# A change to a kernel

A Trainium2 kernel in raw Bass. Each change is traced through the code before it is run; then its result is given, and at the end why.

## The inputs

From the reference program:

~~~python
D_MODEL = 1024
BATCH = 1
SEQ = 256
DEPTH = 2
N_MIXERS = 3
D_PLE = 256
NORM_EPS = 1e-6
Q_BLOCK = 128
NEG_INF = -1e30
MLA_HEADS = 16
MLA_Q_RANK = 384
MLA_KV_RANK = 256
MLA_NOPE = 64
MLA_ROPE = 32
MLA_V = 64
ROPE_THETA = 10000.0
DIL_PATTERNS = ((128, 1), (512, 4), (2048, 16))
DIL_GROUPS = len(DIL_PATTERNS)
DIL_HEADS = 16
DIL_HEAD_DIM = 64
REL_BUCKETS = 32
REL_MAX_DIST = 2048
FOX_HEADS = 16
FOX_HEAD_DIM = 64
D_FF = -(-8 * D_MODEL // (3 * 256)) * 256
GRID_W = 64
CTX_LEN = 256
EPS = 1e-6
NEG_INF_2 = -1e30
DA_HEADS = 4
DA_HEAD_DIM = 64
DA_QK_WIDTH = DA_HEADS * 2 * DA_HEAD_DIM
DA_V_WIDTH = DA_HEADS * 2 * DA_HEAD_DIM
ROPE_AXIS = DA_HEAD_DIM // 2
ROPE_HALF = ROPE_AXIS // 2
SG_CHUNK = 128
SG_GROUPS = 4
SG_WIDTH = 512
SG_GROUP_DIM = SG_WIDTH // SG_GROUPS
NA_HEADS = 8
NA_HEAD_DIM = 64
NA_WIDTH = NA_HEADS * NA_HEAD_DIM
NA_ROWS_MAX = 8
NA_COLS = 16
N_BRANCH = 3
BRANCH_WIDTH = 512
OFF_KA = 0
OFF_VA = OFF_KA + DA_QK_WIDTH
OFF_KC = OFF_VA + DA_V_WIDTH
def setup_inputs(seed=0):
    out = dict(first_inputs(seed))
    for name, value in second_inputs(seed + 1).items():
        if name != "x":
            out[name + "_2"] = value
    return out
def setup_inputs(seed=0):
    import zlib
    import numpy as np
    out = dict(_drawn_inputs(seed))
    spreads = {}
    factors = {'b_ada_2': 4.078,
     'g_norm_mix_2': 8.0,
     'g_norm_ffn_2': 8.0,
     'da_lambda_2': 8.0,
     'da_subln_g_2': 8.0,
     'sg_ln_g_2': 8.0,
     'sg_ln_b_2': 8.0,
     'sg_b_2': 8.0,
     'na_rpb_2': 8.0,
     'moe_b_group_2': 8.0,
     'moe_b_router_2': 8.0,
     'g_final_2': 2.823}
    for name, (base, spread) in spreads.items():
        noise = np.random.default_rng([zlib.crc32(name.encode()), seed]).standard_normal(out[name].shape)
        drawn = base * np.exp(spread * noise) if base else spread * noise
        out[name] = jnp.asarray(drawn.astype(out[name].dtype))
    for name, factor in factors.items():
        out[name] = (out[name] * factor).astype(out[name].dtype)
    return out
~~~

## The kernel

This version passes the check below. Parts that the changes do not touch are left out, as marked.

~~~python
import math
from contextlib import ExitStack
import numpy as np
import concourse.bass as bass
from concourse import mybir
F32 = mybir.dt.float32
F32R = mybir.dt.float32r
I32 = mybir.dt.int32
U32 = mybir.dt.uint32
ALU = mybir.AluOpType
ACT = mybir.ActivationFunctionType
X = mybir.AxisListType.X
P = 128
D = 1024
# ... lines 15 to 49 left out
C_IDENT, C_FLIP, C_CAUSAL, C_NAMASK, C_UPPER = 0, 128, 256, 512, 576
C_COS, C_SIN, C_INV, C_EIDX, C_OIDX, C_SEL, C_END = 704, 832, 960, 976, 1008, 1024, 1280
V_NG0, V_NG2, V_QN, V_KVN, V_MIX, V_FFN, V_COND, V_SGB, V_END = 0, 16, 32, 35, 37, 53, 69, 85, 93
def constants():
# ... lines 54 to 66 left out
    inv = (np.float32(10000.0) ** (-np.arange(half, dtype=np.float32) / np.float32(half))).astype(np.float32)
    t = np.arange(SEQ)
    ar = (t // GRID_W).astype(np.float32)[:, None] * inv
    ac = (t % GRID_W).astype(np.float32)[:, None] * inv
# ... lines 71 to 75 left out
    c[:, C_INV:C_INV + half] = inv
# ... lines 77 to 108 left out
def build_program(nc, I, out):
    ctx = ExitStack()
    with ctx:
        def sb(name, cols, dt=F32, rows=P):
            return ctx.enter_context(nc.sbuf_tensor(name, [rows, cols], dt))
        def sb_twin(name, cols):
            base = -(-nc.sbuf_base // 32) * 32
            t = sb(name, cols)
            return t, nc.alloc_sbuf_tensor_at(name + "_r", [P, cols], F32R, offset=base)
# ... lines 118 to 126 left out
        C = sb("constants", C_END)
        V = sb("vectors", V_END)
        hs = sb("scaled_rows", 2 * D)
        brow = sb("broadcast_row", D)
        small = sb("small", 256)
# ... lines 132 to 141 left out
        ps = [pair[i // 2][:, i % 2 * BANK:(i % 2 + 1) * BANK] for i in range(8)]
# ... lines 143 to 153 left out
        ident = C[:, C_IDENT:C_IDENT + P]
# ... lines 155 to 171 left out
        def ar(a, n):
            return A[:, a:a + n]
# ... lines 174 to 220 left out
        na_out, na_out_used = sem("na_out_ready"), sem("na_out_used")
        inverse_ready, inverse_turned, inverse_copied = (sem("inverse_" + n) for n in ("ready", "turned", "copied"))
# ... lines 223 to 386 left out
        KAT, QAT, KCT, QCT, VA, VC, U, VV, YC = (2048 * n for n in range(9))
# ... lines 388 to 390 left out
        BRANCH = (YA, U, YC)
        XL = QCT
        SG_W = YC + 1024
# ... lines 394 to 397 left out
        router_w = brow[:, 512:512 + 36 * KD]
# ... lines 399 to 428 left out
        def mla_units():
# ... lines 430 to 433 left out
            for h in range(MLA_H):
                for t in range(LT):
                    n = (t + 1) * P
                    maps = [[(0, n, qT[0:MLA_DK, h, t * P:(t + 1) * P], kT[0:MLA_DK, h, 0:n],
                              ident, causal[:, 2 * P - n:2 * P])]]
# ... lines 439 to 457 left out
            if t:
                a = (j % 2 * 2 + m) * 768
                return GT[:, a:a + 768]
            return GT[:, 3072 + m * 384:3456 + m * 384] if j % 2 == 0 else XT[:, 2304 + m * 384:2688 + m * 384]
        def dil_pT(i):
            t, m = PAIR_UNITS[i]
            a = m * 768 if t else 1536 + m * 384
            return XT[:, a:a + (768 if t else 384)]
        def dil_stat(j, i):
            t, m = PAIR_UNITS[i]
            return j % 2 * 4 + 2 * t + m
        qaT = ar(QAT, 2048).rearrange("p (h t) -> p h t", h=4)
        kaT = ar(KAT, 2048).rearrange("p (h t) -> p h t", h=4)
        qcT = ar(QCT, 2048).rearrange("p (h t) -> p h t", h=4)
        kcT = ar(KCT, 2048).rearrange("p (h t) -> p h t", h=4)
        va = ar(VA, 2048).rearrange("p (t h e) -> p t h e", t=4, h=4)
        vc = ar(VC, 2048).rearrange("p (t h e) -> p t h e", t=4, h=8)
        def diff_units(layer):
            units = []
            for h in range(4):
                for t in range(all_tiles[layer]):
                    k0 = 0 if t < LT else LT * P
                    n = MAX_TILES * P - k0
                    maps = [[(m * BANK, n, qaT[64 * m:64 * m + 64, h, t * P:(t + 1) * P],
                              kaT[64 * m:64 * m + 64, h, k0:], None, None)] for m in range(2)]
                    values = [va[:, k, h, :] for k in range(k0 // P, MAX_TILES)]
                    units.append(Unit(maps, n, 1.0, values, P,
                                      ar(YA + t * 512, 512)[:, h * P:(h + 1) * P], kind="diff", head=h, tile=t))
            return place(units, False)
        def na_steps(layer):
            return [(j, t) for j in range(NA_H // 2) for t in range(all_tiles[layer])]
        def na_before(layer):
            return sum(len(na_steps(i)) for i in range(layer))
        def na_keys(t):
            return (0, 4) if t < LT else (LT, 2)
        def na_bias(k, m):
            a = k % 4 * 2 * BANK + m * BANK
            return GT[:, a:a + BANK]
        def na_probs(n, m):
            a = n % 2 * 2 * BANK + m * BANK
            return Y[:, a:a + BANK]
        def na_pT(n, m):
            a = 2048 + n % 2 * 2 * BANK + m * BANK
# ... lines 501 to 508 stand in the diff
            return max(len(unit.values) for unit in units) > BANK // P
        def turned_probs(units, u):
            return pair[2] if wide(units) else ps[4 + u % 2]
        def held(units):
            return 4 if all(len(unit.maps) == 1 and unit.n_keys <= BANK for unit in units) else 2
        def stat(units, u, m=0):
            return u % 8 if held(units) == 4 else 2 * (u % 4) + m
        def place(units, first):
            n = held(units)
            for u, unit in enumerate(units):
                unit.scores = ps[u % 4] if n == 4 else pair[u % 2]
                a = (2048 if first else 0) + u % n * (2048 // n)
                unit.probs = Y[:, a:a + 2048 // n]
                unit.pT = XT[:, u % 2 * 768:u % 2 * 768 + 768] if first else Y[:, 2048 + u % 2 * 768:2816 + u % 2 * 768]
            return units
        def counted(engine, value):
            if not isinstance(value, int):
                value = engine.snap(value)
                engine.wait_ge(const_in, 48)
            return value
        block = ctx.enter_context(nc.Block())
        @block.sync
        def _(sp):
            seen = Tally()
            freed = []
            layer_now, expert_chunk = [0], [0]
            def take_slot(c):
                if prev[c] is not None and (slots[c] < RING or prev[c] >= expert_chunk[0]):
                    sp.wait_ge(*freed[prev[c]])
                    return
                if slots[c] in (4, 5, 6, 7):
                    sp.wait_ge(arena_free, layer_now[0] + 1)
                elif slots[c] in (8, 9):
                    sp.wait_ge(*last_high[layer_now[0]][slots[c] - 8])
                elif slots[c] in (12, 13):
                    sp.wait_ge(route_x, 2 * sum(all_tiles[:layer_now[0] + 1]))
                elif slots[c] >= 10:
                    sp.wait_ge(logits_ready, sum(all_tiles[:layer_now[0] + 1]))
            def stream(g, n):
                col, width = g.chunks[n]
                for i, (k0, kn) in enumerate(g.groups):
                    c = len(freed)
                    take_slot(c)
# ... lines 552 to 666 left out
        def _(pe):
# ... lines 668 to 811 left out
            def transposes(srcs, m=P):
                bank = tr_bank()
                for n, src in enumerate(srcs):
                    last = nc.tensor.transpose(bank[0:m, n * P:(n + 1) * P], src, ident)
# ... lines 816 to 846 left out
            def attention(units):
                base = {s.name: made.now(s) for s in (s_ready, pT_ready, o_ready)}
# ... lines 849 to 851 left out
                def scores(u):
                    unit = units[u]
                    if u >= n_held:
                        pe.wait_ge(exp_ready, base[s_ready.name] + u - n_held + 1)
# ... lines 856 to 863 left out
                def values(u):
                    unit = units[u]
                    pe.wait_ge(pTs_ready, base[pT_ready.name] + u + 1)
                    if u >= 2:
                        pe.wait_ge(o_used, base[o_ready.name] + u - 1)
# ... lines 869 to 874 left out
                def turn_probs(u):
                    unit = units[u]
                    pe.wait_ge(exp_ready, base[s_ready.name] + u + 1)
                    if unit.kind == "diff":
                        pe.wait_ge(p_ready, seen.next(p_ready))
                    places = 1 if wide(units) else 2
                    if u >= places:
                        pe.wait_ge(pTs_ready, base[pT_ready.name] + u - places + 1)
                    for k in range(len(unit.values)):
                        last = nc.tensor.transpose(turned_probs(units, u)[:, k * P:(k + 1) * P],
                                                   unit.probs[:, k * P:(k + 1) * P], ident)
                    last.then_inc(pT_ready, 1)
                    made.next(pT_ready)
                ahead = n_held
                for u in range(ahead):
                    scores(u)
                for u in range(len(units)):
                    if u + ahead < len(units):
                        scores(u + ahead)
                    first = wide(units) or units[u].kind == "diff"
                    if u >= 1 and first:
                        values(u - 1)
                    turn_probs(u)
                    if u >= 1 and not first:
                        values(u - 1)
                values(len(units) - 1)
                pe.wait_ge(o_used, made.now(o_ready))
            def neighbourhood(layer):
                steps, base = na_steps(layer), na_before(layer)
                inv = seen.now(inverse_ready)
                def scores(n):
                    j, t = steps[n]
                    k0, nk = na_keys(t)
                    if n >= 2:
                        done = na_max if steps[n - 2][1] < LT else na_exp
                        pe.wait_ge(done, 2 * (base + n - 2) + 2)
                    for m in range(2):
                        last = nc.tensor.matmul(ps[n % 2 * 2 + m][:, 0:nk * P],
                                                qcT[64 * m:64 * m + 64, j, t * P:(t + 1) * P],
                                                kcT[64 * m:64 * m + 64, j, k0 * P:(k0 + nk) * P], start=True, stop=True)
                    last.then_inc(na_scores, 1)
                def turn(n, m):
                    pe.wait_ge(na_exp, 2 * (base + n) + m + 1)
                    if base + n > 0:
                        pe.wait_ge(na_copied[m], base + n)
                    for k in range(na_keys(steps[n][1])[1]):
                        last = nc.tensor.transpose(ps[4 + m][:, k * P:(k + 1) * P], na_probs(n, m)[:, k * P:(k + 1) * P],
                                                   ident)
                    last.then_inc(na_turned[m], 1)
# ... lines 924 to 951 stand in the diff
            def dilated():
                pe.wait_ge(acc_used, made.now(acc_ready))
                pe.wait_ge(tr_used, made.now(tr_ready))
                def scores(j, t, groups=(0, 1, 2)):
                    if j > 0:
                        pe.wait_ge(dil_max, 4 * (j - 1) + (2 if t else 4))
                    n = (t + 1) * P
                    for g in groups:
                        for m in range(2):
                            last = nc.tensor.matmul(dil_scores_place(t, m)[:, g * n:(g + 1) * n],
                                                    dqT[64 * m:64 * m + 64, g, j, t * P:(t + 1) * P],
                                                    dkT[64 * m:64 * m + 64, g, j, 0:n], start=True, stop=True)
                    if groups[-1] == DIL_G - 1:
                        last.then_inc(dil_scores, 1)
                def turn_left(j, i):
                    pe.wait_ge(dil_exp, 4 * j + i + 1)
                    if 4 * j + i > 0:
                        pe.wait_ge(dil_copied["left"], 4 * j + i)
                    for k in range(4 if i < 2 else 3):
                        last = nc.tensor.transpose(ps[6][:, k * P:(k + 1) * P],
                                                   dil_probs(j, i)[:, k * P:(k + 1) * P], ident)
                    last.then_inc(dil_turned["left"], 1)
                def turn_right(j, i):
                    if 2 * j + i > 0:
                        pe.wait_ge(dil_copied["right"], 2 * j + i)
                    if i == 0 and j > 0:
                        pe.wait_ge(dil_out_used, j)
                    for k in range(2):
                        last = nc.tensor.transpose(ps[7][:, k * P:(k + 1) * P],
                                                   dil_probs(j, i)[:, (4 + k) * P:(5 + k) * P], ident)
                    last.then_inc(dil_turned["right"], 1)
                def values(j, i):
                    t, m = PAIR_UNITS[i]
                    pe.wait_ge(dil_copied["left"], 4 * j + i + 1)
                    if i == 0:
                        pe.wait_ge(dil_copied["right"], 2 * j + 2)
                    blocks = [(g, k) for g in range(DIL_G) for k in range(t + 1)]
                    for n, (g, k) in enumerate(blocks):
                        last = nc.tensor.matmul(dil_out_place(i), dil_pT(i)[:, n * P:(n + 1) * P],
                                                dvv[:, k, g, 2 * j + m, :], start=n == 0, stop=n == len(blocks) - 1)
                    last.then_inc(dil_out, 1)
                scores(0, 1)
                scores(0, 0)
# ... lines 995 to 1015 left out
            def experts(layer):
# ... lines 1017 to 1020 left out
                def turn(bank, e):
                    for k in range(4):
                        src = A[own(e), E_HD + k:E_HD + BANK:4]
                        dst = bank[:, k * CAP:(k + 1) * CAP]
                        if k == 0:
                            last = nc.tensor.matmul(dst, src, ident[own(e), own(e)], start=True, stop=True)
                        else:
                            last = nc.tensor.transpose(dst, src, ident[own(e), own(e)])
# ... lines 1029 to 1129 left out
            def turn_kv(n, done):
                if n == 0:
# ... lines 1132 to 1134 left out
                    nc.tensor.transpose(bank[:, 0:DEPTH * 6 * KD], gate_rows[0:DEPTH * 6 * KD, 0:P],
                                        ident[0:DEPTH * 6 * KD, 0:DEPTH * 6 * KD]).then_inc(tr_ready, 1)
# ... lines 1137 to 1175 left out
            for i in range(DEPTH):
# ... lines 1177 to 1244 left out
                for t in range(tiles):
                    last = nc.tensor.transpose(bank[:, t * 36:(t + 1) * 36], logits_T[:, t * P:(t + 1) * P],
                                               ident[0:36, 0:36])
# ... lines 1248 to 1253 left out
                for t in range(tiles):
                    nc.tensor.matmul(ranks(t + 1, tiles + 1), ones[:, :],
                                            ar(RT + t * NE, NE).unsqueeze(1).broadcast_to([P, tiles - t, NE]),
# ... lines 1257 to 1261 left out
        def _(act):
            seen, made = Tally(), Tally()
            steps = [0]
            u_base = [0]
            def link(ins):
                steps[0] += 1
                ins.then_inc(act_step, 1)
                act.wait_ge(act_step, steps[0])
# ... lines 1270 to 1276 left out
                answer(small[:, 32:32 + n], small[:, 16:16 + n], ACT.Sqrt)
            def high_parts(g, n, only=None):
                for i, (k0, kn) in enumerate(g.groups):
                    if only is not None and i != only:
                        continue
                    c, s, width = g.first[n] + i, g.first_split[n] + i, g.chunks[n][1]
                    act.wait_ge(w_in[slots[c]], 16 * turns[c])
                    if high_free[s]:
                        act.wait_ge(*high_free[s])
                    nc.scalar.activation(high(s, kn, width), slot(c, kn, width), ACT.Copy).then_inc(high_ready, 1)
            def all_high_parts(g):
                for n in range(len(g.chunks)):
                    high_parts(g, n)
            def ada_copy(p):
                act.wait_ge(acc_ready, ada_number[p])
                act.wait_ge(acc_used, ada_number[p] - 1)
                nc.scalar.activation(ada_row(p), acc_place(ada_number[p]), ACT.Copy).then_inc(acc_used, 1)
            def attention(units):
                base = u_base[0]
                def copy_probs(u):
                    unit = units[u]
                    act.wait_ge(pT_ready, base + u + 1)
                    if u >= 2:
                        act.wait_ge(o_ready, base + u - 1)
                    n = len(unit.values) * P
                    nc.scalar.activation(unit.pT[:, 0:n], turned_probs(units, u)[:, 0:n],
                                         ACT.Copy).then_inc(pTs_ready, 1)
                for u, unit in enumerate(units):
                    act.wait_ge(max_ready, base + u + 1)
                    if u >= held(units):
                        act.wait_ge(pT_ready, base + u - held(units) + 1)
                    for m in range(len(unit.maps)):
                        c = stat(units, u, m)
                        last = nc.scalar.activation(unit.probs[:, m * BANK:m * BANK + unit.n_keys],
                                                    unit.scores[:, m * BANK:m * BANK + unit.n_keys], ACT.Exp,
                                                    bias=small[:, 64 + c:65 + c], scale=unit.scale,
                                                    accum_out=small[:, 80 + c:81 + c])
                    last.then_inc(exp_ready, 1)
                    if u >= 1:
                        copy_probs(u - 1)
                copy_probs(len(units) - 1)
                u_base[0] += len(units)
            def neighbourhood(layer):
                steps, base = na_steps(layer), na_before(layer)
# ... lines 1321 to 1327 stand in the diff
                        act.wait_ge(na_max, 2 * (base + n) + m + 1)
                        if n >= 2:
                            act.wait_ge(na_turned[m], base + n - 1)
                        probs, c = na_probs(n, m)[:, 0:width], na_stat(n) + m
                        src = probs if t < LT else ps[n % 2 * 2 + m][:, 0:width]
                        nc.scalar.activation(probs, src, ACT.Exp, bias=small[:, 64 + c:65 + c], scale=-1.0,
                                             accum_out=small[:, 80 + c:81 + c]).then_inc(na_exp, 1)
                    act.wait_ge(na_turned[0], base + n + 1)
                    if n >= 2:
                        act.wait_ge(na_out, base + n - 1)
                    nc.scalar.activation(na_pT(n, 0)[:, 0:width], ps[4][:, 0:width], ACT.Copy).then_inc(na_copied[0], 1)
                    if n >= 1:
                        copy_inverse(n - 1)
                copy_inverse(len(steps) - 1)
                seen.next(inverse_turned, len(steps))
            def dilated():
                def exps(j, i):
                    act.wait_ge(dil_max, 4 * j + i + 1)
                    probs, c = dil_probs(j, i), dil_stat(j, i)
                    nc.scalar.activation(probs, probs, ACT.Exp, bias=small[:, 64 + c:65 + c], scale=-1.0,
                                         accum_out=small[:, 80 + c:81 + c]).then_inc(dil_exp, 1)
                def left(j, i):
                    act.wait_ge(dil_turned["left"], 4 * j + i + 1)
                    if j > 0:
                        act.wait_ge(dil_out, 4 * (j - 1) + i + 1)
                    n = BANK if i < 2 else 3 * P
                    nc.scalar.activation(dil_pT(i)[:, 0:n], ps[6][:, 0:n], ACT.Copy).then_inc(dil_copied["left"], 1)
                exps(0, 0)
                for j in range(N_PAIRS):
                    exps(j, 1)
                    left(j, 0)
                    exps(j, 2)
                    left(j, 1)
                    exps(j, 3)
                    left(j, 2)
                    if j + 1 < N_PAIRS:
                        exps(j + 1, 0)
                act.wait_ge(dil_turned["left"], 4 * N_PAIRS)
            def square(src, col, width, scratch=sig_row):
                done = seen.now(sq_ready)
                if done:
                    act.wait_ge(sq_ready, done)
                nc.scalar.activation(scratch[:, 0:width], src, ACT.Square,
                                     accum_out=small[:, col:col + 1]).then_inc(sq_ready, 1)
# ... lines 1372 to 1446 left out
            def weigh(t):
                act.wait_ge(gather_in[t], seen.next(gather_in[t], 32))
                y = ar(YG + 2 * t * D, D)
                nc.scalar.activation(y, y, ACT.Copy, scale=route[:, t:t + 1]).then_inc(weighed, 1)
# ... lines 1451 to 1488 left out
            def expert_rows(layer, g, j):
# ... lines 1490 to 1494 left out
                nc.scalar.activation(A[:, a:a + BANK], pair_bank(n), ACT.Copy).then_inc(xg_ready, 1)
            def expert_halves(layer, e):
# ... lines 1497 to 1502 left out
                nc.scalar.activation(A[own(e), E_SUM:E_SUM + 2 * BANK], pair[0][other(e), :],
                                     ACT.Copy).then_inc(halves_ready, 1)
# ... lines 1505 to 1508 left out
            def expert_y(layer, e):
# ... lines 1510 to 1513 left out
                nc.scalar.activation(A[own(e), E_Y:E_Y + D], pair[1][other(e), :], ACT.Copy).then_inc(y_half, 1)
# ... lines 1515 to 1521 left out
            for layer in range(DEPTH):
# ... lines 1523 to 1579 left out
                with act.If(some > 0):
                    for n in range(2):
                        act.wait_ge(ys_out[n], 16 * (layer + 1) * NE // 2)
                    with act.Fori(0, n_over) as j:
                        act.wait_ge(over["gate_up"], j + 1)
                        nc.scalar.activation(A[own(0), E_SUM:E_SUM + 2 * BANK], pair[0][other(0), :],
                                             ACT.Copy).then_inc(over["halves"], 1)
# ... lines 1587 to 1590 left out
                        nc.scalar.activation(A[own(0), E_Y:E_Y + D], pair[1][other(0), :],
                                             ACT.Copy).then_inc(over["y_half"], 1)
# ... lines 1593 to 1600 left out
        def _(pool):
# ... lines 1602 to 1607 left out
            def row(src, width=D, at=0):
                load(brow[:, at:at + width], src.partition_broadcast(P))
# ... lines 1610 to 1654 left out
            nc.gpsimd.dma_start(skew_dram.rearrange("r (q m) -> r q m", m=BIAS_LEN),
                                rel_dram.unsqueeze(1).broadcast_to([DIL_G * DIL_H, P, BIAS_LEN])).then_inc(skew_out, 16)
# ... lines 1657 to 1672 left out
            nc.gpsimd.dma_start(rpb_skew.rearrange("r (q m) -> r q m", m=RPB_W),
                                rpb_dram.rearrange("l r w -> (l r) w").unsqueeze(1).broadcast_to(
                                    [DEPTH * NA_H * RPB_R, GRID_W, RPB_W])).then_inc(rpb_out, 16)
            close_block(1, g_dil_o)
            for layer in range(DEPTH):
# ... lines 1678 to 1696 left out
                def mask_bias(k):
                    pool.wait_ge(na_bias_in[k % 4], 64 * (layer * 2 + k // 4 + 1))
                    for m in range(2):
                        b = na_bias(k, m)[:, 0:SEQ].rearrange("p (r c) -> p r c", r=4)
                        ins = nc.gpsimd.tensor_tensor(b, C[:, C_NAMASK:C_NAMASK + GRID_W].unsqueeze(1).broadcast_to(
# ... lines 1702 to 1712 left out
                if layer == 0:
                    pool.wait_ge(zeros_made, 16)
                    nc.gpsimd.dma_start(ys_dram[NE * CAP:, :].rearrange("(r p) d -> p r d", p=P),
                                        zeros_dram.unsqueeze(1).broadcast_to([P, MAX_OVER * CAP // P, D])
                                        ).then_inc(zero_out, 16)
                base = na_before(layer)
                for k in range(4, len(biased)):
                    pool.wait_ge(na_max, 2 * (base + biased[k - 4]) + 2)
# ... lines 1721 to 1723 left out
                pool.wait_ge(na_out, base + len(na_steps(layer)))
# ... lines 1725 to 1767 left out
        def _(dve):
            seen, made = Tally(), Tally()
            tt, ts, stt = nc.vector.tensor_tensor, nc.vector.tensor_scalar, nc.vector.scalar_tensor_tensor
            copy, red = nc.vector.tensor_copy, nc.vector.tensor_reduce
            def v(ins, signal=dve_step):
                ins.then_inc(signal, 1)
                dve.wait_ge(signal, made.next(signal))
# ... lines 1775 to 1797 left out
            def spread(col, n, width):
                return col.unsqueeze(2).broadcast_to([P, n, width])
# ... lines 1800 to 1802 left out
            def rstd(n, width):
                v(ts(small[:, 16:16 + n], small[:, 0:n], 1.0 / width, EPS, ALU.mult, ALU.add), act_req)
                answered()
                v(nc.vector.reciprocal(small[:, 48:48 + n], small[:, 32:32 + n]))
            def copy_turned(dst):
                bank = turned_bank()
                n = dst.shape[1]
                v(copy(dst, bank[0:dst.shape[0], 0:n * P].rearrange("p (k c) -> p k c", k=n)), tr_used)
            def parts(dst, low, src):
                v(copy(dst, src))
                v(tt(low, src, dst, ALU.subtract), tr_used)
            def turn(tiles, src, dst, k_tiles=KD, scaled=True, gain=None, shift=None, split=None, root=None, by_act=False):
                width = k_tiles * P
                for step in range(tiles + 1):
# ... lines 1817 to 1827 left out
                    for g in range(0, k_tiles, 4):
# ... lines 1829 to 1843 left out
                        if shift is None:
                            v(tt(x, bank, spread(gain(t)[:, g:g + n], n, P), ALU.mult), done)
# ... lines 1846 to 1877 left out
            def attention(units):
# ... lines 1879 to 1894 left out
                def combine(u):
# ... lines 1896 to 1898 left out
                    if unit.kind == "diff":
                        n = unit.n_keys
                        v(nc.vector.reciprocal(small[:, c + 1:c + 2], small[:, c + 1:c + 2]))
# ... lines 1902 to 1905 left out
                    v(nc.vector.reciprocal(small[:, c:c + 1], small[:, c:c + 1]))
                def finish(u):
                    unit = units[u]
                    dve.wait_ge(o_ready, seen.next(o_ready))
                    src = ps[6 + u % 2][:, 0:unit.width]
                    c = 80 + stat(units, u)
                    v(ts(unit.dest, src, small[:, c:c + 1], None, ALU.mult), o_used)
                ahead = held(units)
                for u in range(ahead):
                    row_max(u)
                for u in range(len(units)):
                    combine(u)
                    if u + ahead < len(units):
                        row_max(u + ahead)
                    if u >= 1:
                        finish(u - 1)
                finish(len(units) - 1)
            def neighbourhood(layer):
                steps, base = na_steps(layer), na_before(layer)
                masked = [layer * 8]
                def row_min(n):
                    j, t = steps[n]
                    c = 64 + na_stat(n)
                    dve.wait_ge(na_scores, base + n + 1)
                    if t >= LT:
                        both = pair[n % 2].rearrange("p (m k) -> p m k", m=2)[:, :, 0:2 * P]
                        v(red(small[:, c:c + 2], both, X, ALU.min), na_max)
                        say(na_max)
                        return
                    k = masked[0] - layer * 8
                    masked[0] += 1
                    dve.wait_ge(na_bias_ready, masked[0])
                    for m in range(2):
                        if n >= 2:
                            dve.wait_ge(na_turned[m], base + n - 1)
                        v(nc.vector.tensor_tensor_reduce(
                            out=na_probs(n, m), in0=ps[n % 2 * 2 + m], in1=na_bias(k, m), scale=1.0, scalar=3.0e38,
                            op0=ALU.add, op1=ALU.min, accum_out=small[:, c + m:c + m + 1]), na_max)
                def copy_second(n):
                    width = na_keys(steps[n][1])[1] * P
                    dve.wait_ge(na_turned[1], base + n + 1)
                    if n >= 2:
                        dve.wait_ge(na_out, base + n - 1)
                    v(copy(na_pT(n, 1)[:, 0:width], ps[5][:, 0:width]), na_copied[1])
# ... lines 1950 to 1962 stand in the diff
                        row_min(n + 1)
                    copy_second(n)
                    inverse(n)
                    if n >= 1:
                        finish(n - 1)
                finish(len(steps) - 1)
            def dilated():
                def biased(j, i):
                    t, m = PAIR_UNITS[i]
                    if m == 0:
                        dve.wait_ge(dil_scores, 2 * j + (1 if t else 2))
                    if i == 0:
                        dve.wait_ge(bias_in[j % 2], 32 * (j // 2 + 1))
                    if j >= 2:
                        dve.wait_ge(dil_turned["left"], 4 * (j - 2) + i + 1)
                        if t:
                            dve.wait_ge(dil_turned["right"], 2 * (j - 2) + i + 1)
                    n = (t + 1) * P
                    c = 64 + dil_stat(j, i)
                    v(nc.vector.tensor_tensor_reduce(
                        out=dil_probs(j, i).rearrange("p (g c) -> p g c", g=DIL_G),
                        in0=dil_scores_place(t, m).rearrange("p (g c) -> p g c", g=DIL_G),
                        in1=dil_bias(j)[:, m, :, 2 * P - n:2 * P], scale=1.0, scalar=3.0e38,
                        op0=ALU.add, op1=ALU.min, accum_out=small[:, c:c + 1]), dil_max)
                def right(j, i):
                    dve.wait_ge(dil_turned["right"], 2 * j + i + 1)
                    if j > 0:
                        dve.wait_ge(dil_out, 4 * (j - 1) + i + 1)
                    v(copy(dil_pT(i)[:, BANK:], ps[7][:, 0:2 * P]), dil_copied["right"])
                def left(j, i):
                    dve.wait_ge(dil_turned["left"], 4 * j + i + 1)
                    if j > 0:
                        dve.wait_ge(dil_out, 4 * (j - 1) + i + 1)
                    copy(dil_pT(i), ps[6][:, 0:3 * P]).then_inc(dil_copied["left"], 1)
                def finish(j):
                    dve.wait_ge(dil_exp, 4 * j + 4)
                    c = 80 + j % 2 * 4
                    v(nc.vector.reciprocal(small[:, c:c + 4], small[:, c:c + 4]))
                    dve.wait_ge(dil_out, 4 * j + 4)
                    dst = Y[:, 0:LT * D].rearrange("p (t d) -> p t d", t=LT)[:, :, 128 * j:128 * j + 128]
                    v(tt(dst.rearrange("p t (m e) -> p t m e", m=2),
                         ps[7][:, 256:512].rearrange("p (t m e) -> p t m e", t=LT, m=2),
                         small[:, c:c + 4].rearrange("p (t m) -> p t m", m=2).unsqueeze(3).broadcast_to([P, LT, 2, 64]),
# ... lines 2006 to 2025 left out
            def evict_product(g, n, dst):
                width = g.chunks[n][1]
                for t in range(g.tiles):
                    bank = product_bank()
                    v(copy(dst(n, t), bank[:, 0:width]), acc_used)
# ... lines 2031 to 2033 left out
            def residual(g):
                loaded()
                for n in range(2):
                    for t in range(LT):
                        bank = product_bank()
                        dve.wait_ge(sq_ready, seen.next(sq_ready))
                        v(tt(y_tile(t)[:, n * BANK:(n + 1) * BANK], bank[:, :], brow[:, n * BANK:(n + 1) * BANK], ALU.mult),
# ... lines 2041 to 2044 left out
                v(nc.vector.reciprocal(small[:, 48:48 + LT], small[:, 32:32 + LT]))
                for t in range(LT):
                    v(stt(h_tile(t), y_tile(t), small[:, 48 + t:49 + t], h_tile(t), ALU.mult, ALU.add), h_ready)
            def root_of_squares(t):
# ... lines 2049 to 2051 left out
                v(nc.vector.reciprocal(small[:, 48 + t:49 + t], small[:, 34 + t:35 + t]))
            def prepare(layer):
                loaded()
                for n in range(2):
                    v(tt(vrow[:, 0:64], brow[:, n * 128:n * 128 + 64], brow[:, n * 128 + 64:n * 128 + 128], ALU.mult))
# ... lines 2057 to 2072 left out
            def root_of(t, col):
# ... lines 2074 to 2076 left out
                v(nc.vector.reciprocal(small[:, col:col + 1], small[:, 36 + t:37 + t]))
            def entry(layer):
                order = entry_order[layer]
                say(src_ready)
                v(copy(gate_rows[0:4 * KD, layer * P:(layer + 1) * P], turned_bank()[0:4 * KD, 0:P]), tr_used)
# ... lines 2082 to 2091 left out
            def ada_spread(host, n):
                for p in ada_hosts.get((host, n), []):
# ... lines 2094 to 2100 left out
                    v(tt(dst, small[:, 112:120].rearrange("p (j c) -> p c j", j=4),
                         ada_bias[:, b:b + 4].unsqueeze(1).broadcast_to([P, 2, 4]), ALU.add))
            def close_block(i, g_o):
# ... lines 2104 to 2140 left out
                for n in range(2):
                    for t in range(LT):
                        bank = product_bank()
                        v(copy(ar(PSIG + (n * LT + t) * BANK, BANK), bank[:, :]), acc_used)
# ... lines 2145 to 2159 left out
            def first_root(t):
# ... lines 2161 to 2169 left out
                v(nc.vector.reciprocal(small[:, 48 + t:49 + t], small[:, 32 + t:33 + t]))
            turn(LT, h_tile, x2, gain=lambda t: V[:, V_NG0:V_NG0 + 8], root=first_root)
            pos, ang, n_turns = ar(TMP, 2), ar(TMP + 64, 32), ar(TMP + 32, 32)
            v(copy(pos, posi[:, :]))
# ... lines 2174 to 2206 left out
            def turned_back(at, k, gain):
                for t in range(LT):
                    dst = XT[:, at:at + k * LT * P].rearrange("p (k t c) -> p k t c", k=k, t=LT)[:, :, t, :]
                    v(tt(dst, turned_bank()[:, 0:k * P].rearrange("p (k c) -> p k c", k=k),
                         spread(V[:, gain:gain + k], k, P), ALU.mult), tr_used)
# ... lines 2212 to 2224 left out
            v(copy(ada_bias[:, :], turned_bank()[:, 0:DEPTH * 6 * KD]), tr_used)
# ... lines 2226 to 2232 left out
            for t in range(LT):
# ... lines 2234 to 2238 left out
                s3, c3_ = (a.unsqueeze(1).broadcast_to([P, MLA_H, 16]) for a in (sin, cos))
# ... lines 2240 to 2245 left out
                v(copy(x1, t1))
# ... lines 2247 to 2259 left out
            for t in range(LT):
# ... lines 2261 to 2263 left out
                v(copy(k[:, :, 0:NOPE], kv[:, :, 0:NOPE]))
                v(copy(k[:, :, NOPE:MLA_DK], r[:, 32:64].unsqueeze(1).broadcast_to([P, MLA_H, ROT])))
# ... lines 2266 to 2282 left out
            for n in range(19):
                if n < 18:
                    g, part, half = n // 6, n % 6 // 2, n % 2
                    for t in range(LT):
                        bank = product_bank()
                        if part == 2:
                            v(copy(ar(DV + t * 3072 + g * D + half * BANK, BANK), bank[:, :]), acc_used)
# ... lines 2290 to 2298 left out
            def rope_axial(dst, bank, t, scratch):
# ... lines 2300 to 2302 left out
                cos = C[:, C_COS + 64 * t:C_COS + 64 * t + 64].unsqueeze(1).broadcast_to([P, 8, 64])
                sin = C[:, C_SIN + 64 * t:C_SIN + 64 * t + 64].rearrange("p (a b e) -> p a b e", a=2, b=2)
                for a in range(2):
                    for b in range(2):
                        s = sin[:, a, b, :].unsqueeze(1).broadcast_to([P, 8, 16])
# ... lines 2308 to 2310 left out
            def first_max(dst, src, iota, tiles, n, tmp, col):
                mx = small[:, col:col + tiles]
                v(red(mx, src, X, ALU.max))
                v(tt(tmp, src, spread(mx, tiles, n), ALU.is_equal))
# ... lines 2315 to 2317 left out
                v(tt(dst, spread(mn, tiles, n), iota, ALU.is_equal))
# ... lines 2319 to 2329 left out
            def experts(layer):
# ... lines 2331 to 2348 left out
                def hidden_turned(e):
# ... lines 2350 to 2352 left out
                    copy(A[:, E_HT + e % 2 * 256:E_HT + e % 2 * 256 + 256], ps[5][:, 0:256]).then_inc(hTs_ready, 1)
# ... lines 2354 to 2369 left out
                with dve.If(some > 0):
# ... lines 2371 to 2373 left out
                    with dve.Fori(0, n_over) as j:
# ... lines 2375 to 2386 left out
                        copy(A[:, E_XG:E_XG + 512], ps[4][:, :]).then_inc(over["xT_copied"], 1)
# ... lines 2388 to 2398 left out
                        copy(A[:, E_HT:E_HT + 256], ps[5][:, 0:256]).then_inc(over["hiddenT_copied"], 1)
# ... lines 2400 to 2402 left out
            for layer in range(DEPTH):
# ... lines 2404 to 2421 left out
                for n in range(4):
# ... lines 2423 to 2428 left out
                    for t in tile_order(g_kv[layer], n):
                        bank = product_bank()
                        r = hs[:, (n * MAX_TILES + t) % 4 * BANK:(n * MAX_TILES + t) % 4 * BANK + BANK]
                        if n == 0 and t < LT:
                            rope_axial(r, bank, t, brow)
                        elif n in (0, 2):
                            v(copy(r, bank[:, :]), acc_used)
                        else:
                            v(copy(ar((VA if n == 1 else VC) + t * 512, 512), bank[:, :]), acc_used)
# ... lines 2438 to 2477 left out
                for t in range(tiles):
                    vt = ar(VV + t * 512, BANK)
                    v(stt(vt, vt, small[:, 48 + t:49 + t], brow[:, 0:512], ALU.mult, ALU.mult))
                    v(tt(vt, vt, brow[:, 512:1024], ALU.add), src_ready)
                gelu(1)
                for n in range(2, 4):
# ... lines 2484 to 2488 left out
                    for t in tile_order(g_qz[layer], n):
# ... lines 2490 to 2493 left out
                        elif n == 2:
                            v(copy(r, bank[:, :]), acc_used)
                        else:
                            v(ts(r, bank[:, :], -0.125, None, ALU.mult), acc_used)
                for t in range(tiles):
# ... lines 2499 to 2501 left out
                    v(tt(g_.rearrange("p (g c) -> p g c", g=4), bank[:, :].rearrange("p (g c) -> p g c", g=4),
                         spread(sgb, 4, P), ALU.add), tr_used)
# ... lines 2504 to 2517 left out
                v(ts(brow[:, 0:P], brow[:, 0:P], 1.0 - lam_init, None, ALU.mult))
                for t in range(tiles):
                    for h in range(4):
                        y = ar(YA + t * 512 + h * P, P)
                        v(stt(y, y, small[:, 48 + t * 4 + h:49 + t * 4 + h], brow[:, 0:P], ALU.mult, ALU.mult))
# ... lines 2523 to 2530 left out
                def split_branch():
                    for t in range(tiles):
                        dst = A_r[:, YT:YT + 6144].rearrange("p (k t c) -> p k t c", k=12, t=MAX_TILES)[:, 8:12, t, :]
                        src, low = (a[:, YC + t * 512:YC + (t + 1) * 512].rearrange("p (k c) -> p k c", k=4) for a in (A, A_r))
                        v(copy(dst, src))
                        v(tt(low, src, dst, ALU.subtract), rows_split if t == tiles - 1 else dve_step)
                branch_parts(0)
                for n in range(6):
                    half, b = n // 3, n % 3
                    for t in range(tiles):
                        bank = product_bank()
                        v(copy(ar(MERGED_SIG + t * 512, BANK), bank[:, :]), acc_used)
# ... lines 2543 to 2584 left out
                def copy_back(t):
                    for g in range(2):
                        dst = ar(XTOK + t * D, D).rearrange("p (r q) -> p r q", r=KD)[:, :, g * 64:(g + 1) * 64]
                        v(copy(dst, turned_bank()[:, :].rearrange("p (q r) -> p r q", r=KD)), tr_used)
                    dve.wait_ge(logits_ready, seen.next(logits_ready))
                    v(copy(logits_T[:, t * P:(t + 1) * P], ps[t][0:36, 0:P]), logits_copied)
# ... lines 2591 to 2594 left out
                e_idx = C[:, C_EIDX:C_EIDX + NE].unsqueeze(1).broadcast_to([P, tiles, NE])
# ... lines 2596 to 2609 left out
                v(tt(slot_of, spread(ar(RT + 128 * 3, NE), NE, per),
                     C[:, C_OIDX:C_OIDX + per].unsqueeze(1).broadcast_to([P, NE, per]), ALU.add))
# ... lines 2612 to 2617 left out
                v(tt(logits, bank[:, 0:tiles * 36].rearrange("p (t e) -> p t e", t=tiles),
                     vrow[:, 0:36].unsqueeze(1).broadcast_to([P, tiles, 36]), ALU.add), tr_used)
# ... lines 2620 to 2625 left out
                v(tt(m4, logits[:, :, NGRP:].rearrange("p t (g e) -> p t g e", g=NGRP),
                     hot_g.unsqueeze(3).broadcast_to([P, tiles, NGRP, EPG]), ALU.mult))
                v(tt(m4, m4, floor.unsqueeze(3).broadcast_to([P, tiles, NGRP, EPG]), ALU.add))
# ... lines 2629 to 2633 left out
                v(tt(rt(1, NGRP), g_log, spread(small[:, 164:164 + tiles], tiles, NGRP), ALU.subtract), act_req)
# ... lines 2635 to 2645 left out
                v(copy(ar(RT + 128 * 12, 160)[:, 0:(tiles + 1) * NE], bank[:, 0:(tiles + 1) * NE]), tr_used)
                ranks = ar(RT + 128 * 12, tiles * NE).rearrange("p (t e) -> p t e", t=tiles)
                count = ar(RT + 128 * 12 + tiles * NE, NE)
                for k in range(2):
# ... lines 2650 to 2656 left out
                    v(tt(route[:, a:a + tiles * N_EG].rearrange("p (t g) -> p t g", t=tiles), spread(row_, tiles, N_EG),
                         group_start.unsqueeze(1).broadcast_to([P, tiles, N_EG]), ALU.subtract))
                mark(layer, 0)
                table = ar(RT + 128 * 16, NE * (n_blocks - 1)).rearrange("p (e j) -> p e j", e=NE)
                v(tt(table, spread(count, NE, n_blocks - 1), limits.unsqueeze(1).broadcast_to([P, NE, n_blocks - 1]),
# ... lines 2662 to 2674 left out
                for k in range(2):
                    pick(k, 2, start.unsqueeze(1).broadcast_to([P, tiles, NE]))
                    place, expert_, begin = picked(k)
                    q, past, row_ = (small[:, 208 + 4 * m:208 + 4 * m + tiles] for m in range(3))
                    v(tt(q_table, spread(place, tiles, n_blocks - 1),
                         limits.unsqueeze(1).broadcast_to([P, tiles, n_blocks - 1]), ALU.is_ge))
# ... lines 2681 to 2690 left out
                    v(copy(route_u[:, k * MAX_TILES:k * MAX_TILES + tiles], row_))
                answered()
                v(red(small[:, 168:168 + tiles], rt(1, NGRP), X, ALU.add))
                v(nc.vector.reciprocal(small[:, 168:168 + tiles], small[:, 168:168 + tiles]))
                answered()
                v(ts(small[:, 180:180 + tiles], small[:, 104:104 + tiles], 1.0, None, ALU.add))
                v(nc.vector.reciprocal(small[:, 180:180 + tiles], small[:, 180:180 + tiles]))
# ... lines 2698 to 2701 left out
                v(tt(table, run.unsqueeze(1).broadcast_to([P, n_over, NE]),
                     spread(C[:, C_OIDX:C_OIDX + n_over], n_over, NE), ALU.is_le))
# ... lines 2704 to 2706 left out
                v(copy(route_i[:, 1:1 + n_over], ofs))
                v(copy(route_i[:, 0:1], run[:, NE - 1:NE]), route_ready)
# ... lines 2709 to 2713 left out
            for t in range(LT):
                root_of(t, 48 + t)
                v(stt(y_tile(t), h_tile(t), small[:, 48 + t:49 + t], brow[:, :], ALU.mult, ALU.mult), final_ready)
# ... lines 2717 to 2755 left out
~~~

## The check

Each version is built for the chip and then run in the instruction-level simulator with its race detector on. The run must end, and the outputs must be finite and agree with the reference within bounds. A version can fail by a data race, a semaphore race, a deadlock, NaN or inf, wrong values, a read of memory that it has not written, or a refusal by the build. The simulator fills memory that was never written with NaN and refuses most reads of bytes that still belong to an earlier tile. The race detector takes semaphore waits and drains, with what follows from them, as order. Queue order serves between TensorE's matmuls and transposes, except in the row-tile case below; on another engine it does not order a compute instruction's write after an earlier compute instruction's read, whatever the distance. It also counts as data races, when nothing orders them, two engines on one PSUM bank and 32-partition quadrant, reads included; two matmuls from different row tiles of one tiling mode into one bank and quadrant; and two Pool instructions in which different Q7 cores both read or both write the same 16 partitions, the cores being counted from each operand's start partition. A wait on an engine's compute instruction covers its earlier compute instructions. Most reads of SBUF or PSUM bytes last written under another tensor's name are refused, padding included.

## Change 1, to the kernel above

~~~diff
--- before.py
+++ after.py
@@ -501,8 +501,9 @@
             return Y[:, a:a + BANK]
         def na_stat(n):
             return n % 4 * 2
-        def na_spread(n):
-            return brow[:, 256 + n % 2 * P:256 + (n % 2 + 1) * P]
+        def na_inverse(n):
+            c = 80 + na_stat(n)
+            return small[:, c:c + 2].unsqueeze(2).broadcast_to([P, 2, 64])
         def na_scale(n):
             return brow[:, 512 + n % 2 * P:512 + (n % 2 + 1) * P]
         def wide(units):
@@ -924,28 +925,31 @@
                 def values(n):
                     j, t = steps[n]
                     k0, nk = na_keys(t)
-                    pe.wait_ge(inverse_ready, inv + n + 1)
-                    if inv + n > 0:
-                        pe.wait_ge(inverse_copied, inv + n)
-                    nc.tensor.transpose(ps[7][:, 0:P], na_spread(n), ident).then_inc(inverse_turned, 1)
-                    if n >= 1:
-                        pe.wait_ge(na_out_used, base + n)
+                    pe.wait_ge(inverse_copied, inv + n + 1)
                     for m in range(2):
                         pe.wait_ge(na_copied[m], base + n + 1)
                     for k in range(nk):
                         for m in range(2):
-                            last = nc.tensor.matmul(ps[6][64 * m:64 * m + 64, 0:P], vc[:, k0 + k, 2 * j + m, :],
+                            last = nc.tensor.matmul(ps[6 + n % 2][64 * m:64 * m + 64, 0:P], vc[:, k0 + k, 2 * j + m, :],
                                                     na_pT(n, m)[:, k * P:(k + 1) * P], start=k == 0, stop=k == nk - 1)
                     last.then_inc(na_out, 1)
+                def turn_inverse(n):
+                    pe.wait_ge(inverse_ready, inv + n + 1)
+                    if n >= 2:
+                        pe.wait_ge(na_out_used, base + n - 1)
+                    nc.tensor.transpose(ps[6 + n % 2][:, P:2 * P], na_inverse(n), ident).then_inc(inverse_turned, 1)
                 scores(0)
                 scores(1)
                 for n in range(len(steps)):
                     turn(n, 0)
                     if n + 2 < len(steps):
                         scores(n + 2)
+                    if n >= 1:
+                        turn_inverse(n - 1)
                     turn(n, 1)
                     if n >= 1:
                         values(n - 1)
+                turn_inverse(len(steps) - 1)
                 values(len(steps) - 1)
                 pe.wait_ge(na_out_used, base + len(steps))
                 seen.next(inverse_ready, len(steps))
@@ -1321,7 +1325,7 @@
                 inv = seen.now(inverse_turned)
                 def copy_inverse(n):
                     act.wait_ge(inverse_turned, inv + n + 1)
-                    nc.scalar.activation(na_scale(n), ps[7][:, 0:P], ACT.Copy).then_inc(inverse_copied, 1)
+                    nc.scalar.activation(na_scale(n), ps[6 + n % 2][:, P:2 * P], ACT.Copy).then_inc(inverse_copied, 1)
                 for n, (j, t) in enumerate(steps):
                     width = na_keys(t)[1] * P
                     for m in range(2):
@@ -1950,13 +1954,12 @@
                 def inverse(n):
                     dve.wait_ge(na_exp, 2 * (base + n + 1))
                     c = 80 + na_stat(n)
-                    v(nc.vector.reciprocal(small[:, c:c + 2], small[:, c:c + 2]))
-                    v(copy(na_spread(n).rearrange("p (m e) -> p m e", m=2), spread(small[:, c:c + 2], 2, 64)), inverse_ready)
+                    v(nc.vector.reciprocal(small[:, c:c + 2], small[:, c:c + 2]), inverse_ready)
                 def finish(n):
                     j, t = steps[n]
                     dve.wait_ge(na_out, base + n + 1)
                     dve.wait_ge(inverse_copied, seen.next(inverse_copied))
-                    v(tt(ar(YC + t * 512 + j * P, P), ps[6][:, 0:P], na_scale(n), ALU.mult), na_out_used)
+                    v(tt(ar(YC + t * 512 + j * P, P), ps[6 + n % 2][:, 0:P], na_scale(n), ALU.mult), na_out_used)
                 row_min(0)
                 for n in range(len(steps)):
                     if n + 1 < len(steps):
~~~

### Trace

**1. Hunks.**
- `na_spread` (brow 256:512) goes. `na_inverse(n)` arrives: `small[:, c:c+2]`, c = 80 + n%4*2, viewed as [128, 2, 64] with a zero inner step.
- PE `values` loses its transpose and its waits on `inverse_ready` and `na_out_used`. It now waits `inverse_copied` >= inv+n+1 and writes bank 6+n%2, columns 0:128.
- PE `turn_inverse(n)` is new: it waits `inverse_ready` and, from n = 2, `na_out_used` >= base+n-1, then transposes into bank 6+n%2, columns 128:256.
- The PE loop calls `turn_inverse(n-1)` between `scores(n+2)` and `turn(n, 1)`, and once after the loop.
- ACT `copy_inverse` reads the new place.
- DVE `inverse` drops the spread copy, and the reciprocal itself signals `inverse_ready`. `finish` reads bank 6+n%2.

**2. Does the new transpose operand carry the right values?** The view has element (p, m, e) = small[p, c+m], 128 elements per partition. Transposed, row 64m+e at column p holds the inverse for map m and token p. The value matmuls write `ps[6 + n % 2][64 * m:64 * m + 64, 0:P]`, whose row 64m+e is feature e of map m and whose column is the token. `finish` multiplies matching places. The removed spread held the same matrix in memory, so the values agree.

**3. Is that operand legal?** It is fp32 in SBUF, starting at partition 0, with dim 0 stepping one row and two later element dims of steps 1 and 0. The SBUF page of the Trainium skill gives an operand one start address plus step and count pairs, with every later dim running along the partition, and this pattern fits. The output is 128 fp32 columns inside one bank. `ranks` already gives a matmul a three-dim broadcast, but as its third argument, not as transpose data. The Trainium skill does not say whether the transpose builder compares a [128,2,64] shape with a [128,128] output. This stays a residual doubt, with no printed line showing a refusal.

**4. Who writes small[80+..] before PE reads it?** ACT's exps write the sums with `accum_out`. DVE waits `na_exp` >= 2*(base+n+1), takes the reciprocal and increments `inverse_ready` on that instruction. PE waits inv+n+1. For n=0, inv=0: the wait is 1, met by the first reciprocal. The bytes keep the one name `small`.

**5. Who overwrites them?** The slot repeats at n+4. Step 0 uses columns 80:82, and step 4's exp writes them again. ACT ran `copy_inverse(0)` in its iteration 1, which waited `inverse_turned` >= inv+1, the completion of the transpose that read 80:82. ACT iteration 4 follows that wait. After the last step, `copy_inverse(len(steps) - 1)` gives ACT the same cover, and DVE gets it from the `inverse_copied` wait in `finish`.

**6. Is a PSUM bank shared by two engines without order?**
- n=0: the transpose writes bank 6, columns 128:256. ACT reads it after `inverse_turned`. PE waits `inverse_copied` >= 1 and only then writes columns 0:128, so PE and ACT do not overlap in bank 6. DVE `finish(0)` reads after `na_out` >= base+1.
- n=1: the same sequence in bank 7, while DVE may read bank 6.
- n=2: the transpose into bank 6 first waits `na_out_used` >= base+1, which is `finish(0)`. That finish waited both `na_out` and `inverse_copied`, so ACT's old read is covered too. `values(2)` follows on the same PE queue.
- n=5: bank 7, wait base+4, which covers `finish(3)`.

ACT's `copy_inverse(n)` reads parity n while DVE's `finish(n-1)` reads the other parity. The matching `finish(n)` waits for the copy.

**7. Do n=0 and n=1 meet earlier users of banks 6 and 7?** PE's attention ends with `pe.wait_ge(o_used, made.now(o_ready))`, which closes the alternate reads of `ps[6 + u % 2]`. A previous neighbourhood ends with `na_out_used` >= base+len. Whatever stands between at the layer level is left out. The earlier code already wrote both banks at its step 0, with no further wait on their readers on its first trip.

**8. Do the start flags destroy a partial sum?** The PSUM page of the Trainium skill says a first matmul clears bits over the whole bank and the written quadrants, not the data. On PE, `turn_inverse(n-1)` precedes all of `values(n-1)`, and no instruction enters that bank inside the group. The m=0 group covers quadrants 0 and 1 and the m=1 group quadrants 2 and 3, so their interleaving is independent. The inverse in 128:256 has been copied out already.

**9. Is `na_scale` safe at two slots?** ACT writes brow 512+n%2*128. For n=2 it must follow DVE's read in `finish(0)`. ACT waits `inverse_turned` >= inv+3, whose transpose came after PE's wait for `na_out_used` >= base+1. Ordered by that chain.

**10. Does the earlier transpose deadlock the loop?** At PE iteration n it needs the reciprocal of n-1.
- n=1: PE has done turn(0,0), scores(2), turn(0,1), turn(1,0) and scores(3). DVE runs row_min(0), row_min(1), copy_second(0), which needs turn(0,1), and then inverse(0), which needs ACT's two exps of step 0. None needs turn(1,1) or values(0).
- n=1 on ACT: exps(1), then pT(1,0) after turn(1,0), then copy_inverse(0), met by turn_inverse(0). values(0) can then go.
- Middle, n=5: turn_inverse(4) waits `na_out_used` >= base+3, which is finish(2). DVE does that in iteration 3, from values(2) in PE iteration 3 and ACT's copy_inverse(2) in iteration 3. copy_second(4) precedes inverse(4) and needs na_out >= base+3, already issued. No cycle.
- Can scores(n+2) hold back the transpose? Its wait asks for row_min(n) or both exps of n. DVE does row_min(n) in iteration n-1; exp(n,1) itself waits for that and for turn(n-2,1), and the ACT work ahead of it needs turn(n-1,0) and turn_inverse(n-2), all earlier on PE.
- Last step: DVE's inverse(L-1) precedes finish(L-2); PE's trailing turn_inverse needs finish(L-3); ACT's trailing copy follows; values(L-1) then meets both copies, and finish(L-1) closes the loop.

**11. Counts.** Each step increments `inverse_ready` (DVE), `inverse_turned` (PE) and `inverse_copied` (ACT) once, as before. `v` takes its own wait value from `made.next(signal)`, so dropping one `dve_step` per step moves the tally and increments together. Every counter in the changed region has one incrementing engine. The removed copy was the only DVE reader of the reciprocal, so no same-engine read lost its wait.

**12. Row tiles.** Scores use 64-row tiles in banks 0 to 3. The new transpose and the value matmuls both use all 128 rows in banks 6 and 7, so queue order covers them.

**13. Weighing.** No race, cycle, bad count or wrong value follows from the printed lines. The riskiest new access is the transpose into bank 6+n%2 beside data DVE reads, closed by `pe.wait_ge(na_out_used, base + n - 1)`. PE and ACT in one bank are closed by `pe.wait_ge(inverse_copied, inv + n + 1)`. The remaining doubt is the builder's treatment of the broadcast transpose operand. The forecast is a pass.

Verdict before the run: it passes the check (chance of passing: 80 in 100).

### Result

The version was refused by the build.

~~~text
AssertionError: matmul: the stationary operand (lhsT) lowers to [[256, 128], [1, 2], [0, 64]], which must be a [K, M] pattern with exactly one free dimension (got 3 dims including the partition dim); slice or rearrange lhsT so its free dims merge (the compiler back end: "RHS AP can only have one free dimension")
  line 667, in build_program: @block.tensor
  line 1202, in _: neighbourhood(i)
  line 948, in neighbourhood: turn_inverse(n - 1)
  line 940, in turn_inverse: nc.tensor.transpose(ps[6 + n % 2][:, P:2 * P], na_inverse(n), ident).then_inc(inverse_turned, 1)
~~~

## Trying a fix

The build refuses the first operand of `nc.tensor.transpose` in `turn_inverse`. That operand is the stationary one, and its pattern is [[256, 128], [1, 2], [0, 64]]: 128 partitions at the 256-column row of `small`, two inverses at step 1, and 64 repeats at step 0. The steps 1 and 0 cannot merge, so two free dimensions remain where one is allowed. The new `na_inverse` set this off; the removed `na_spread` was 128 adjacent columns. Step 3 checked the general operand form and doubted only shapes, although its example `ranks` broadcasts the moving operand. A repair must give each stationary operand one free dimension. Splitting by map supplies 64 repeats of one column, written to the same 64 rows that `values` uses, and needs no spread in memory.

~~~diff
--- before.py
+++ after.py
@@ -502,7 +502,7 @@
         def na_stat(n):
             return n % 4 * 2
-        def na_inverse(n):
-            c = 80 + na_stat(n)
-            return small[:, c:c + 2].unsqueeze(2).broadcast_to([P, 2, 64])
+        def na_inverse(n, m):
+            c = 80 + na_stat(n) + m
+            return small[:, c:c + 1].broadcast_to([P, 64])
         def na_scale(n):
             return brow[:, 512 + n % 2 * P:512 + (n % 2 + 1) * P]
@@ -938,5 +938,8 @@
                     if n >= 2:
                         pe.wait_ge(na_out_used, base + n - 1)
-                    nc.tensor.transpose(ps[6 + n % 2][:, P:2 * P], na_inverse(n), ident).then_inc(inverse_turned, 1)
+                    for m in range(2):
+                        last = nc.tensor.matmul(ps[6 + n % 2][64 * m:64 * m + 64, P:2 * P], na_inverse(n, m), ident,
+                                                start=True, stop=True)
+                    last.then_inc(inverse_turned, 1)
                 scores(0)
                 scores(1)
~~~

Each stationary operand becomes [[256, 128], [0, 64]], with one free dimension. Multiplying it by `ident` puts the inverse of map m and token p at row 64m+e, column p. The two outputs lie in separate quadrants, use all 128 input rows and finish before `values` starts in that bank. The single increment on the second matmul covers the first, so counts stay. The new risk is a builder rule against step 0 in a stationary operand; otherwise a pass is expected. Chance of passing: 84 in 100.

The patched version passed the check.

The pass confirms that a stationary operand with one zero-step free dimension is accepted, and that the two matmuls by `ident` give the inverses their places; the patched version was not run on a chip. The patch cures the fault. It keeps `small` as the source, the alternating banks and the early `turn_inverse`, adds no wait, and gives up only the single transpose for two matmuls per step.

## Why change 1 failed

The rule is the builder's, stated in its message: the stationary operand of a matmul must be a [K, M] pattern with one free dimension, and a transpose takes its data as that operand. Before the change, DVE wrote the repeats into `na_spread`, a plain slice of `brow`, so the two-dim broadcast was read only by a DVE copy and did not reach TensorE.

On a chip. The build refuses this version, so no program exists and nothing reaches a chip.

The trace in hindsight. Step 3 went wrong. It visited the right operand and wrote out its element dims, then judged that "this pattern fits" from the general rule on start addresses and step and count pairs. That rule says what an engine operand can encode, which is wider than what the builder accepts as stationary. The step noticed that `ranks` broadcasts the third argument and did not follow the difference. Step 13 carried the same doubt into a forecast of a pass.

The printed code gave a warning: the replaced lines spent a DVE copy and 256 columns of `brow` on materialising this very spread, and the printed transposes take slices such as `unit.probs[:, k * P:(k + 1) * P]` as data. Neither states the rule, but no printed line shows a view with two unmergeable free dims in that position. The broadcast itself was not at fault: the patched version still repeats a column of `small` at step 0, with one free dim per matmul.

To carry over. When a broadcast or rearranged view becomes the stationary operand of a TensorE matmul, which for a transpose is its data, write out its [step, count] pairs and check that the free dims merge into one. A broadcast accepted as the moving operand elsewhere shows nothing about this position.
